# A change to a kernel

A Trainium2 kernel in raw Bass. Each change is traced through the code before it is run; then its result is given, and at the end why.

## The inputs

From the reference program:

~~~python
D_MODEL = 1024
BATCH = 1
SEQ = 256
DEPTH = 2
HEAD_DIM = 64
Q_BLOCK = 128
ROPE_THETA = 10000.0
NORM_EPS = 1e-6
A_HEADS = 8
A_KV_HEADS = 2
IDX_HEADS = 4
IDX_DIM = 64
DSA_TOPK = 256
B_HEADS = 8
B_KV_HEADS = 2
SWA_WINDOW = 128
C_HEADS = 8
C_KV_HEADS = 2
CMP_STRIDE = 16
CMP_LEN = 2 * CMP_STRIDE
CMP_HIDDEN = 128
SLC_BLOCK = 64
SLC_TOPN = 16
NSA_WINDOW = 512
D_HEADS = 8
Q_LORA = 256
KV_LORA = 128
NOPE_DIM = 64
ROPE_DIM = 32
V_DIM = 64
N_EVEN = (DEPTH + 1) // 2
N_ODD = DEPTH // 2
AB_SPLITS = (A_HEADS * HEAD_DIM, A_KV_HEADS * HEAD_DIM, A_KV_HEADS * HEAD_DIM, IDX_HEADS * IDX_DIM, IDX_DIM, IDX_HEADS, A_HEADS * HEAD_DIM, B_HEADS * HEAD_DIM, B_KV_HEADS * HEAD_DIM, B_KV_HEADS * HEAD_DIM, B_HEADS * HEAD_DIM)
AB_COLS = sum(AB_SPLITS)
AB_WIDTH = (A_HEADS + B_HEADS) * HEAD_DIM
CD_SPLITS = (C_HEADS * HEAD_DIM,) + (C_KV_HEADS * HEAD_DIM,) * 6 + (C_HEADS * 3, C_HEADS * HEAD_DIM, Q_LORA, KV_LORA, ROPE_DIM, D_HEADS * V_DIM)
DEPTH_2 = 1
N_MOD = 6
def setup_inputs(seed=0):
    out = dict(first_inputs(seed))
    for name, value in second_inputs(seed + 1).items():
        if name != "x":
            out[name + "_2"] = value
    return out
def setup_inputs(seed=0):
    import zlib
    import numpy as np
    out = dict(_drawn_inputs(seed))
    spreads = {}
    factors = {'a_qk_norm': 8.0,
     'a_kidx_norm': 3.982,
     'b_qk_norm': 8.0,
     'b_sinks': 64.0,
     'cd_norm': 4.69,
     'c_q_norm': 8.0,
     'c_k_norm': 8.0,
     'c_cmp_pe': 4.367,
     'd_q_lat_norm': 8.0,
     'd_kv_lat_norm': 7.853,
     'd_nope_norm': 8.0,
     'd_rope_norm': 8.0,
     'norm1_g_2': 40.739,
     'lambda_q1_2': 8.0,
     'lambda_k1_2': 8.0,
     'lambda_q2_2': 3.318,
     'lambda_k2_2': 8.0,
     'subln_g_2': 200.0,
     'pool_scale_2': 4.389,
     'norm2_g_2': 24.718,
     'b_router_group_2': 44.443,
     'b_router_expert_2': 48.363,
     'final_g_2': 25.505}
    for name, (base, spread) in spreads.items():
        noise = np.random.default_rng([zlib.crc32(name.encode()), seed]).standard_normal(out[name].shape)
        drawn = base * np.exp(spread * noise) if base else spread * noise
        out[name] = jnp.asarray(drawn.astype(out[name].dtype))
    for name, factor in factors.items():
        out[name] = (out[name] * factor).astype(out[name].dtype)
    return out
~~~

## The kernel

This version passes the check below. Parts that the changes do not touch are left out, as marked.

~~~python
import math
from contextlib import ExitStack
import numpy as np
import concourse.bass as bass
from concourse import mybir
P = 128
D = 1024
SEQ = 256
NT = SEQ // P
KD = D // P
HD = 64
NEG = -1.0e30
REMOVED = -3.0e38
EPS = 1e-6
TOPK_ROUNDS = min(256, SEQ // 4) // 8
N_CMP = SEQ // 16 - 1
NE = 32
FC = 4
CAP = 32
# ... lines 20 to 57 left out
SM, SM_N = offsets(SMALL_SIZES)
# ... lines 59 to 64 left out
def build(nc, x, ab_w, ab_out_w, cd_w, cmp_w1, cmp_w2, uq_w, ukv_w, cd_out_w, ada_w, ada_b, in_w, pool_mt, pool_w,
          router_w, out_w, norm_rows, gate_w, up_w, down_w, consts, smalls, out):
    F32, BF16, U8 = mybir.dt.float32, mybir.dt.bfloat16, mybir.dt.uint8
    ALU, ACT, AX = mybir.AluOpType, mybir.ActivationFunctionType, mybir.AxisListType
    ctx = ExitStack()
    with ctx:
# ... lines 71 to 88 left out
        def upto(name, n):
            return sem(name), before_stage.get(name, 0) + n
        def sem(name):
            name = stage_of.get(name, name)
            if name not in made:
                made[name] = ctx.enter_context(nc.semaphore("s_" + name))
            return made[name]
        ring = [sb(f"ring{i}", [P, SLOT]) for i in range(SLOTS)]
        X = sb("X", [P, NT, D])
        hT = sb("hT", [P, KD, SEQ])
        Y = sb("Y", [P, NT, AB_N])
        MOD = sb("MOD", [P, 6, D])
# ... lines 101 to 104 left out
        SMB = sb("SMB", [P, SM_N])
# ... lines 106 to 108 left out
        st = sb("st", [P, 64])
        st2 = sb("st2", [P, 64])
        rs = sb("rs", [P, 64])
        mhalf = sb("mhalf", [P, 64])
        mx = sb("mx", [P, 24 * 4])
# ... lines 114 to 125 left out
        rt = sb("rt", [P, NT, 5, 36])
        share = sb("share", [P, P])
        RW = sb("RW", [P, KD, 36])
        cs = sb("cs", [P, 2, KD])
        WT = sb("WT", [P, NT, NE])
        banks = ctx.enter_context(nc.psum_tensor("banks", [P, 8, 512], F32))
        bank = [banks[:, i, :] for i in range(8)]
        MK = sb("MK", [P, NT, NE])
        PM = sb("PM", [P, NT, NE])
        crowd = sb("crowd", [P, 1], mybir.dt.int32)
        zerob = sb("zerob", [P, 512], BF16)
        extra = sb("extra", [P, D])
        def const(name, rows=P):
            a, n = CO[name]
            return C[0:rows, a:a + n]
        def small(name, rows=P):
            a, n = SM[name]
            return SMB[0:rows, a:a + n]
        ident = const("ident")
# ... lines 145 to 162 left out
        def part(a, n, k=1):
            return qt_flat[:, a:a + n].rearrange("p (k n) -> p k n", k=k)
# ... lines 165 to 169 left out
        ones = qt_flat[:, 2688:2816]
# ... lines 171 to 173 left out
        SEL, SW, SWT = spare(0), spare(256), spare(512)
# ... lines 175 to 177 left out
        def add_cols(tag, w, total, some=None, k=KD):
# ... lines 179 to 239 left out
        hT_flat = hT[:, :, :].rearrange("p k n -> p (k n)")
# ... lines 241 to 298 left out
        def _(sp):
            def load_x(t):
                sp.dma_start(X[:, t, :], x[t * P:(t + 1) * P, :]).then_inc(sem(f"ld_x{t}"), 16)
            load_x(0)
            sp.dma_start(C[:, 0:P], consts[:, 0:P]).then_inc(sem("ld_id"), 16)
            sp.dma_start(SMB[:, 0:KD], smalls[:, 0:KD]).then_inc(sem("ld_col"), 16)
            load_x(1)
            for i, (name, parts, _) in enumerate(chunks):
                if name == "abin1":
                    sp.dma_start(C[:, P:CO_N], consts[:, P:CO_N]).then_inc(sem("ld_c"), 16)
                    sp.dma_start(SMB[:, KD:SM_N], smalls[:, KD:SM_N]).then_inc(sem("ld_s"), 16)
                if i >= SLOTS:
                    s, n = chunks[i - SLOTS][2]
                    sp.wait_ge(*upto(s, n))
                for off, n, k, src in parts:
                    dst = ring[i % SLOTS][:, off:off + n].rearrange("p (k n) -> p k n", k=k)
                    sp.dma_start(dst, src).then_inc(sem(f"slot{i % SLOTS}"), 16)
                if name == "abin5":
                    sp.dma_start(mod_flat[:, 0:3584], ada_b[:, 0:3584]).then_inc(sem("ld_b"), 16)
                    sp.dma_start(RW[:, :, :], router_w.rearrange("(p k) n -> p k n", k=KD)).then_inc(sem("ld_r"), 16)
                if name == "cdout1":
                    sp.wait_ge(*upto("dq_T", 8))
                    sp.dma_start(mod_flat[:, 3584:5120], ada_b[:, 3584:5120]).then_inc(sem("ld_b"), 16)
                if name == "win0":
                    sp.wait_ge(*upto("pv", U0[3]))
                    sp.dma_start(mod_flat[:, 5120:6144], ada_b[:, 5120:6144]).then_inc(sem("ld_b"), 16)
            srcs = [lambda e: gate_w[bass.ds(e, 1), :, :].rearrange("e (p k) f -> p (e k) f", k=KD),
                    lambda e: up_w[bass.ds(e, 1), :, :].rearrange("e (p k) f -> p (e k) f", k=KD),
                    lambda e: down_w[bass.ds(e, 1), :, :].rearrange("e (p c) n -> p (e c) n", c=FC)]
            def load_expert(j, e):
# ... lines 329 to 334 stand in the diff
                    sp.wait_ge(*upto("pv", U0[4]))
                    gate2 = gate_w[2:3, :, :].rearrange("e (p k) f -> p (e k) f", k=KD)
# ... lines 337 to 342 stand in the diff
            sp.wait_ge(*upto("moe_xn", NT))
            sp.dma_start(mod_flat[:, D:5 * D].rearrange("p (k n) -> p k n", k=KD), srcs[1](2)).then_inc(sem("ahead1"), 16)
            def load_pairs(slot_free):
# ... lines 346 to 351 left out
                with sp.Fori(2, NE // 2 - 1) as i:
# ... lines 353 to 358 left out
                for j in (2, 3, 4, 5):
                    slot_free(j, NE - 4 + j // 3)
                    load_expert(j, NE - 2 + j // 3)
            def load_gathered(j, e, freed_by):
                sp.wait_ge(*upto("g_down" if j % 3 == 2 else "g_gu", freed_by + 1))
                load_expert(j, e)
            def dense_free(j, e):
                if j % 3 < 2:
                    sp.wait_ge(*upto("gu_mm", e * FC + FC))
                else:
                    sp.wait_ge(*upto("down_mm", e + 1))
# ... lines 370 to 383 stand in the diff
                load_gathered(5, 3, 1)
                for j in (3, 4, 5):
                    load_gathered(j, 5, 1 if j == 3 else 3)
                for e in range(6, NE - 2):
                    for j in range(3):
                        load_gathered(3 * (e % 2) + j, e, e - 2)
                for e in (NE - 2, NE - 1):
                    for j in range(2):
                        load_gathered(3 * (e % 2) + j, e, e - 2)
                load_gathered(2, NE - 2, NE - 4)
                sp.wait_ge(*upto("g_down", NE - 2))
                down = srcs[2](NE - 1)
                for half in range(2):
                    sp.dma_start(ring[eslot(5)][:, 2048 * half:2048 * half + 2048].rearrange("p (k n) -> p k n", k=2),
# ... lines 398 to 400 left out
            for t in range(NT):
                for c in range(2):
                    sp.wait_ge(*upto("out", 2 * t + c + 1))
                    sp.dma_start(out[t * P:(t + 1) * P, 512 * c:512 * c + 512], X[:, t, 512 * c:512 * c + 512])\
                      .then_inc(sem("st"), 16)
            sp.wait_ge(*upto("st", 32 * NT))
# ... lines 407 to 413 left out
        def _(pool):
            pool.memset(mhalf[:, :], -0.5).then_inc(sem("half"), 1)
            pool.wait_ge(*upto("half", 1))
            for n, (name, a, k) in enumerate(ROOTS):
                r = N_CMP if name == "kc" else P
                pool.wait_ge(*upto("ms", n + 1))
                pool.tensor_tensor(rs[0:r, a:a + k], st2[0:r, a:a + k], mhalf[0:r, a:a + k], ALU.pow)\
                    .then_inc(sem("root"), 1)
                if name == "dh1":
                    for t in range(NT):
# ... lines 424 to 426 left out
                        pool.tensor_tensor(q3, q3, small("gain_dq").unsqueeze(1).to_broadcast([P, 8, 96]), ALU.mult)\
                            .then_inc(sem("l_gain"), 1)
                        pool.tensor_tensor(k3[:, :, 0:64], k3[:, :, 0:64],
                                           small("gain_dk").unsqueeze(1).to_broadcast([P, 8, 64]), ALU.mult)\
                            .then_inc(sem("l_gain"), 1)
        @block.scalar
# ... lines 433 to 438 stand in the diff
                if col is None:
                    act.activation(hT[:, 0:4, ts], bank[4 + 2 * t][:, :].rearrange("p (k n) -> p k n", k=4), ACT.Copy)\
                       .then_inc(sem(tag + "_Ta"), 1)
                    return
                a = SM[col][0]
                for k in range(4):
                    ins = act.activation(hT[:, k, ts], bank[4 + 2 * t][:, k * P:(k + 1) * P], ACT.Copy,
                                         scale=SMB[:, a + k:a + k + 1])
                ins.then_inc(sem(tag + "_Ta"), 1)
            def evac_cols(tag, total, own=None):
                for c in range(-(-total // 512)):
                    n = min(512, total - 512 * c)
# ... lines 451 to 459 left out
            def squares_of_x(name, t):
                sumsq(X[:, t, :], st[:, t:t + 1], name + "_ss", Y[:, t, D:2 * D])
            exps = [0]
            def exp_unit(u):
# ... lines 464 to 468 left out
                scale = 96 ** -0.5 if kind == "D" else 0.125
                for h in range(4):
                    act.activation(PB[:, u % 2, h * K:(h + 1) * K], score_of(u, h), ACT.Exp,
                                   bias=nmx[:, 4 * u + h:4 * u + h + 1], scale=scale,
                                   accum_out=sm[:, 4 * u + h:4 * u + h + 1]).then_inc(sem("exp"), 1)
                if kind == "B":
                    act.activation(sk[:, 4 * u:4 * u + 4], sk[:, 4 * u:4 * u + 4], ACT.Exp).then_inc(sem("sinkexp"), 1)
            def evac_PT(u):
# ... lines 477 to 481 left out
                act.activation(PTB[:, u % 2, 0:nb, :], banks[:, b:b + nb, :], ACT.Copy).then_inc(sem("ptA"), 1)
# ... lines 483 to 499 left out
            act.activation(cs[:, 1, :], small("c_col"), ACT.Silu).then_inc(sem("c_e"), 1)
# ... lines 501 to 506 left out
            def query_squares(c, t, squares):
                act.wait_ge(*upto("abin_mm", 2 * c + t + 1))
                act.activation(squares, bank[t][:, :], ACT.Square).then_inc(sem("ab_sq"), 1)
                take_ab(c, t)
            for t in range(NT):
                act.wait_ge(*upto("abin_mm", t + 1))
                act.activation(scrA[:, 512 + 64 * t:576 + 64 * t], bank[t][:, AB["ki"]:AB["ki"] + 64], ACT.Square,
                               accum_out=st[:, 32 * t:32 * t + 1])
# ... lines 515 to 517 left out
            for t in range(NT):
                act.wait_ge(*upto("abin_mm", t + 3))
                act.activation(scrA[:, 256 + P * t:384 + P * t], bank[t][:, 0:128], ACT.Square).then_inc(sem("ab_sq"), 1)
# ... lines 521 to 523 left out
            act.activation(QT[:, 10:12, :], bank[4][:, :], ACT.Copy).then_inc(sem("abi_Ta"), 1)
            act.wait_ge(*upto("abi_T", 2))
            act.activation(QT[:, 12, :], bank[5][:, 0:256], ACT.Copy).then_inc(sem("abi_Ta"), 1)
# ... lines 527 to 531 left out
            act.wait_ge(*upto("ms", ROOT["abk1"]))
# ... lines 533 to 535 left out
            act.activation(QT[:, 8:10, :], bank[4][:, :], ACT.Copy).then_inc(sem("abB_Ta"), 1)
            for i in range(2):
                act.wait_ge(*upto("abB_T", 2 + i))
                act.activation(QT[:, 4 + 2 * i:6 + 2 * i, :], bank[5 + i][:, :], ACT.Copy).then_inc(sem("abB_Ta"), 1)
# ... lines 540 to 542 left out
            for i in range(2):
                act.wait_ge(*upto("abA_T", 1 + i))
                act.activation(QT[:, 2 * i:2 * i + 2, :], bank[2 + i][:, :], ACT.Copy).then_inc(sem("abA_Ta"), 1)
# ... lines 546 to 572 left out
            act.activation(tmp[:, 0:128], bank[5][:, 0:128], ACT.Copy).then_inc(sem("cmp_c"), 1)
            def take_queries(t):
                act.wait_ge(*upto("cdin_mm", 4 + t + 1))
                act.activation(scrA[:, 1024 + 512 * t:1536 + 512 * t], bank[t][:, :], ACT.Square).then_inc(sem("qc_sq"), 1)
# ... lines 577 to 584 left out
            for half in range(2):
                act.wait_ge(*upto("ukv_mm", half + 1))
                b3 = bank[2 + half][:, :].rearrange("p (h d) -> p h d", h=4)
                act.activation(Dk[:, 0, :].rearrange("p (h d) -> p h d", h=8)[:, 4 * half:4 * half + 4, 0:64],
                               b3[:, :, 0:64], ACT.Copy).then_inc(sem("d_a"), 1)
                act.activation(Dv[:, 0, 256 * half:256 * half + 256].rearrange("p (h d) -> p h d", h=4),
                               b3[:, :, 64:128], ACT.Copy).then_inc(sem("d_a"), 1)
            act.wait_ge(*upto("kc_raw", 1))
            act.activation(kcv[0:N_CMP, 2, :], kcv[0:N_CMP, 0, :], ACT.Square).then_inc(sem("kc_sq"), 1)
            act.wait_ge(*upto("uq_mm", 1))
            act.activation(Dq[0][:, 0:512], bank[7][:, :], ACT.Copy).then_inc(sem("d_a"), 1)
            act.wait_ge(*upto("uq_mm", 2))
            for t in range(NT):
                act.activation(Dq[t][:, 512:768], bank[2][:, 256 * t:256 * t + 256], ACT.Copy).then_inc(sem("d_a"), 1)
            def square_latents(t):
                act.activation(Dsq[:, t, 0:768], Dq[t], ACT.Square).then_inc(sem("d_sq"), 1)
# ... lines 601 to 610 left out
            act.activation(QT[:, 4:6, :], bank[4][:, :], ACT.Copy).then_inc(sem("cdc_Ta"), 1)
            act.wait_ge(*upto("cdc_T", 3))
            act.activation(QT[:, 2:4, :], bank[7][:, :], ACT.Copy).then_inc(sem("cdc_Ta"), 1)
# ... lines 614 to 623 left out
            def turned_compressed():
                for t in range(NT):
                    act.wait_ge(*upto("c_T", t + 1))
                    act.activation(scrB[:, P * t:P * t + P], bank[4 + t][:, 0:P], ACT.Copy).then_inc(sem("c_Ta"), 1)
# ... lines 628 to 643 left out
            act.activation(lam[:, 2:4], lam[:, 0:2], ACT.Exp).then_inc(sem("lam_e"), 1)
            for t in range(NT):
                act.wait_ge(*upto("cdout_x", 3 + t))
                squares_of_x("e1", t)
                turned_rows("e1x", t)
            for c in evac_cols("win", 2048):
                pass
            for j in range(0, 4, 2):
                act.wait_ge(*upto("eq_T", j + 1))
                act.activation(QT[:, 2 * j:2 * j + 2, :], bank[4 + j % 4][:, :], ACT.Copy).then_inc(sem("eq_Ta"), 1)
            def heads_squared(t):
                act.wait_ge(*upto("post", U0[3] + 2 * t + 2))
                act.activation(Y[:, t, 2048:2560], Y[:, t, 0:512], ACT.Square)\
                   .then_inc(sem("esub_sq"), 1)
            attention(3, lambda u: heads_squared(0) if u == U0[3] + 2 else None)
# ... lines 659 to 673 stand in the diff
                    if c == 0 and not first:
                        act.wait_ge(*upto("hid", e * FC))
                    act.activation(sig[:, c, :], bank[c][:, 0:SEQ], ACT.Silu).then_inc(sem("hid_e"), 1)
            def take_tokens(q, half):
                act.wait_ge(*upto("g_x", 2 * q + half + 3))
                act.wait_ge(*upto("g_gu", 4 * q))
                act.activation(XG[:, 4 * half:4 * half + 4, :],
                               bank[3 * half][:, :].rearrange("p (k n) -> p k n", k=4), ACT.Copy).then_inc(sem("g_xc"), 1)
# ... lines 682 to 686 left out
            def take_hidden(e):
# ... lines 688 to 690 left out
                act.activation(HG, hidden_psum(e // 4)[:, 0:128], ACT.Copy).then_inc(sem("g_hc"), 1)
            act.wait_ge(*upto("g_x", 1))
            act.activation(GX[:, 0:512], bank[0][:, :], ACT.Copy).then_inc(sem("g_rowa"), 1)
            act.wait_ge(*upto("g_x", 3))
# ... lines 695 to 716 left out
        def _(v):
            count = {}
            def go(ins, name):
                ins.then_inc(sem(name), 1)
                count[name] = count.get(name, 0) + 1
            def link(ins, name="dve"):
                go(ins, name)
                v.wait_ge(*upto(name, count[name]))
            roots = [0]
            def means(k, scale, rws=P, a=0, eps=EPS):
                go(v.tensor_scalar(st2[0:rws, a:a + k], st[0:rws, a:a + k], scale, eps, ALU.mult, ALU.add), "ms")
            def rooted():
                roots[0] += 1
                v.wait_ge(*upto("root", roots[0]))
# ... lines 731 to 733 left out
            def turned_rows(tag, t, col=None):
                v.wait_ge(*upto(tag + "_T", 2 * t + 2))
                dst = hT[:, 4:8, t * P:(t + 1) * P]
                src = bank[5 + 2 * t][:, :].rearrange("p (k n) -> p k n", k=4)
                if col is None:
                    go(v.tensor_copy(dst, src), tag + "_Tv")
                else:
                    a = SM[col][0]
                    go(v.tensor_tensor(dst, src, bc_dim(SMB[:, a + 4:a + 8], 4, P), ALU.mult), tag + "_Tv")
# ... lines 743 to 756 left out
            def add_x(tag, j, gate=None, scale=None):
                c, t = j // 2, j % 2
                cols = slice(512 * c, 512 * c + 512)
                v.wait_ge(*upto(tag + "_mm", j + 1))
                src = bank[j % 4][:, :]
                if gate is not None:
                    link(v.tensor_tensor(tmp[:, :], src, MOD[:, gate, cols], ALU.mult))
                    src = tmp[:, :]
                link(v.tensor_tensor(X[:, t, cols], X[:, t, cols], src, ALU.add), tag + "_x")
                if scale is not None:
                    link(v.tensor_tensor(Y[:, t, cols], X[:, t, cols], MOD[:, scale, cols], ALU.mult))
            def add_and_norm(tag, name, turned, gate=None, rows_=None, col=None, beside=lambda n: None):
                scale = None if rows_ is None else rows_[0]
                for j in range(3):
                    add_x(tag, j, gate, scale)
                    beside(j)
                scale_x(name, 0, rows_)
                beside(3)
                turned_rows(turned, 0, col)
                beside(4)
                add_x(tag, 3, gate, scale)
                beside(5)
                scale_x(name, 1, rows_)
                beside(6)
                turned_rows(turned, 1, col)
# ... lines 782 to 799 left out
            def max_unit(u):
# ... lines 801 to 804 left out
                scale = 96 ** -0.5 if kind == "D" else 0.125
# ... lines 806 to 868 left out
            def weigh(c, ks=range(KD)):
                if ks[0] == 0:
                    arrived(v, f"ada{c}")
                    if c > 1:
                        v.wait_ge(*upto("ada_s", c - 1))
# ... lines 874 to 882 left out
            def ada(c):
                v.wait_ge(*upto("ada_s", c + 1))
# ... lines 885 to 1060 left out
                go(v.tensor_scalar(m0[:, 3:7], s0[:, 3:7], 1.0 / HD, EPS, ALU.mult, ALU.add), "ms")
# ... lines 1062 to 1233 left out
            for t in range(NT):
                v.wait_ge(*upto("pool_y", t + 1))
                go(v.tensor_tensor(Y[:, t, 512:1024], bank[6 + t][:, :], small("pool_scale"), ALU.mult), "pool_yv")
            attention(3, last_during, expert_rows)
# ... lines 1238 to 1288 stand in the diff
                with v.Fori(0, NE) as e:
                    for c in range(FC):
                        v.wait_ge(*upto("hid_e", e * FC + (c + 1)))
                        v.tensor_tensor(hid[:, c, :], sig[:, c, :], bank[c][:, SEQ:2 * SEQ], ALU.mult).then_inc(sem("hid"), 1)
                    v.wait_ge(*upto("down_mm", e + 1))
                    for j in range(4):
                        t, c = j // 2, j % 2
                        a = yacc[t][:, 512 * c:512 * c + 512]
                        v.scalar_tensor_tensor(out=a, in0=bank[4 + j][:, :], scalar=WT[:, t, bass.ds(e, 1)], in1=a,
                                               op0=ALU.mult, op1=ALU.add).then_inc(sem("acc"), 1)
                v.wait_ge(*upto("acc", 4 * NE))
            def quad(a, q):
                return a[:, :, 4 * q:4 * q + 4].unsqueeze(3).to_broadcast([P, NT, 4, CAP])
# ... lines 1302 to 1314 stand in the diff
            def hidden(e):
                v.wait_ge(*upto("g_sig", e + 1))
                if e > 0:
                    v.wait_ge(*upto("g_ht", e))
                v.tensor_tensor(HID, SIG, bank[1][64:128, 0:256], ALU.mult).then_inc(sem("g_hid"), 1)
            def outputs(e):
# ... lines 1321 to 1324 left out
                for c in range(4):
                    ins = v.tensor_tensor(YE[CAP * s:CAP * s + CAP, 256 * c:256 * c + 256], bank[2][CAP * c:CAP * c + CAP, 0:256],
                                          MOD[CAP * s:CAP * s + CAP, 5, 256 * c:256 * c + 256], ALU.mult)
                ins.then_inc(sem("g_ye"), 1)
            def turned(q):
                v.wait_ge(*upto("g_swt", q + 1))
# ... lines 1331 to 1349 stand in the diff
                for e in range(NE):
                    q = e // 4
                    if e < NE - 1:
                        hidden(e)
                    if e == NE - 2:
                        hidden(NE - 1)
                    if e % 4 == 0:
                        turned(q)
                        if q + 1 < QUADS:
                            select(q + 1)
                            spread(q + 1)
                    outputs(e)
                for t in range(NT):
                    o = slice(2 * t, 2 * t + 1)
                    v.wait_ge(*upto("sum_ss", 2 * t + 2))
                    go(v.tensor_scalar(st2[:, t:t + 1], st[:, o], st[:, 2 * t + 1:2 * t + 2], D * EPS, ALU.add, ALU.add), "ms")
                    rooted()
                    for c in range(2):
                        cols = slice(512 * c, 512 * c + 512)
                        v.scalar_tensor_tensor(out=X[:, t, cols], in0=bank[4 + 2 * t + c][:, :], scalar=rs[:, t:t + 1],
                                               in1=MOD[:, 0, cols], op0=ALU.mult, op1=ALU.mult).then_inc(sem("out"), 1)
# ... lines 1371 to 1386 left out
        def _(pe):
# ... lines 1388 to 1406 left out
            def rows_copied(tag, t):
                pe.wait_ge(*upto(tag + "_Ta", t + 1))
                pe.wait_ge(*upto(tag + "_Tv", t + 1))
# ... lines 1410 to 1427 left out
            def normed_rows(name, tag, chunk=None):
                def ready(t):
                    pe.wait_ge(*upto(name + "_xn", t + 1))
                    if t == 1 and chunk is not None:
                        pe.wait_ge(*upto("ada_v", chunk + 1))
                    turn_rows(tag, 0, t)
                    rows_copied(tag, t)
                return ready
# ... lines 1436 to 1522 left out
            def ada_sum(c):
# ... lines 1524 to 1526 left out
                pe.matmul(ada_bank(c)[:, :], share[:, :], ada_acc(c), start=True, stop=True).then_inc(sem("ada_s"), 1)
# ... lines 1528 to 1632 left out
            pe.matmul(bank[6][:, 0:64], tmp[:, 0:128], const("fold"), start=True, stop=True).then_inc(sem("cmp_t"), 1)
# ... lines 1634 to 1686 left out
            def compressed():
                pe.wait_ge(*upto("vc_own", 1))
                for t in range(NT):
                    pe.wait_ge(*upto("c_exp", t + 1))
                    pe.transpose(bank[4 + t][:, 0:P], tmp[:, P * t:P * t + P], ident).then_inc(sem("c_T"), 1)
# ... lines 1692 to 1746 left out
            def third_outputs(t):
                if t == 1:
                    pe.wait_ge(*upto("ada_v", 12))
                pe.wait_ge(*upto("esub", t + 1))
# ... lines 1751 to 1768 stand in the diff
                expert_landed(pe, e, s, i, 1)
                for c in range(FC):
                    if not first:
                        pe.wait_ge(*upto("hid", e * FC + (c - 3)))
                    for w, a in ((wg, 0), (wu, SEQ)):
                        for k in range(KD):
                            ins = pe.matmul(bank[c][:, a:a + SEQ], w(k)[:, c:512:FC], hT[:, k, :],
# ... lines 1776 to 1780 left out
                for c in range(FC):
                    pe.wait_ge(*upto("hid", e * FC + (c + 1)))
                    for j in range(4):
                        ins = pe.matmul(bank[4 + j][:, :], hid[:, c, (j // 2) * P:(j // 2 + 1) * P],
# ... lines 1785 to 1800 stand in the diff
                    for t in range(NT):
                        ins = pe.matmul(bank[3 * half][:, P * k:P * k + P], Y[:, t, 4 * half + k:D:KD], SEL[:, t, :],
                                        start=(t == 0), stop=(t == NT - 1))
                ins.then_inc(sem("g_x"), 1)
# ... lines 1805 to 1859 left out
            def turn_spread(q):
                pe.wait_ge(*upto("g_sw", q + 1))
                pe.wait_ge(*upto("g_xc", q * 2 + 1))
                for t in range(NT):
                    ins = pe.transpose(bank[0][:, P * t:P * t + P], SW[:, t, :], ident)
                ins.then_inc(sem("g_swt"), 1)
            def add_outputs(q, last=False):
                pe.wait_ge(*upto("g_swc", q + 1))
                pe.wait_ge(*upto("g_ye", q * 4 + 4))
                for j in range(4):
                    ins = pe.matmul(bank[4 + j][:, :], SWT[:, j // 2, :], YE[:, 512 * (j % 2):512 * (j % 2) + 512],
                                    start=False, stop=last)
                    if last:
# ... lines 1873 to 1885 stand in the diff
                    for k in range(4):
                        ins = pe.transpose(bank[3 * half][:, P * k:P * k + P], GX[:, 4 * half + k:D:KD], ident)
                    ins.then_inc(sem("g_x"), 1)
            def four_experts(q):
                for s in range(4):
# ... lines 1891 to 1897 left out
                        gather(q + 1, s - 1)
                    turn_hidden(q, s)
# ... lines 1900 to 1906 stand in the diff
                four_experts(0)
                with pe.Fori(1, QUADS - 1) as q:
                    four_experts(q)
# ... lines 1910 to 2008 left out
~~~

## The check

Each version is built for the chip and then run in the instruction-level simulator with its race detector on. The run must end, and the outputs must be finite and agree with the reference within bounds. A version can fail by a data race, a semaphore race, a deadlock, NaN or inf, wrong values, a read of memory that it has not written, or a refusal by the build. The simulator fills memory that was never written with NaN and refuses most reads of bytes that still belong to an earlier tile. The race detector takes semaphore waits and drains, with what follows from them, as order. Queue order serves between TensorE's matmuls and transposes, except in the row-tile case below; on another engine it does not order a compute instruction's write after an earlier compute instruction's read, whatever the distance. It also counts as data races, when nothing orders them, two engines on one PSUM bank and 32-partition quadrant, reads included; two matmuls from different row tiles of one tiling mode into one bank and quadrant; and two Pool instructions in which different Q7 cores both read or both write the same 16 partitions, the cores being counted from each operand's start partition. A wait on an engine's compute instruction covers its earlier compute instructions. Most reads of SBUF or PSUM bytes last written under another tensor's name are refused, padding included.

## Change 1, to the kernel above

~~~diff
--- before.py
+++ after.py
@@ -329,6 +329,7 @@
                 k = KD if j % 3 < 2 else FC
                 sp.dma_start(ring[eslot(j)][:, :].rearrange("p (k n) -> p k n", k=k), srcs[j % 3](e))\
                   .then_inc(sem(f"slot{eslot(j)}"), 16)
+            gate3, down2 = srcs[0](3), srcs[2](2)
             for j in range(6):
                 if j == 4:
                     sp.wait_ge(*upto("pT", U0[4]))
@@ -337,6 +338,12 @@
                     for half, dst in enumerate((scrA, scrB)):
                         sp.dma_start(dst.rearrange("p (k n) -> p k n", k=4), gate2[:, 4 * half:4 * half + 4, :])\
                           .then_inc(sem("ahead0"), 16)
+                    sp.dma_start(Y[:, :, D:2 * D].rearrange("p t (k n) -> p t k n", k=2),
+                                 gate3[:, 4:8, :].rearrange("p (t k) n -> p t k n", t=2)).then_inc(sem("ahead3"), 16)
+                    sp.wait_ge(*upto("ada_s", 12))
+                    sp.dma_start(extra[:, :].unsqueeze(1), down2[:, 3:4, :]).then_inc(sem("ahead2"), 16)
+                    sp.wait_ge(*upto("esub", 2))
+                    sp.dma_start(SMB[:, KD:KD + D].unsqueeze(1), down2[:, 2:3, :]).then_inc(sem("ahead2"), 16)
                 s, n = chunks[NFRONT - SLOTS + j][2]
                 sp.wait_ge(*upto(s, n))
                 load_expert(j, j // 3)
@@ -370,14 +377,9 @@
             sp.wait_ge(*upto("flag", 1))
             crowded = sp.value_load(crowd[0:1, 0:1], min_val=0, max_val=1)
             with sp.If(crowded == 0):
-                gate3, down2 = srcs[0](3), srcs[2](2)
+                sp.dma_start(hT_flat.rearrange("p (k n) -> p k n", k=4), gate3[:, 0:4, :]).then_inc(sem("ahead3"), 16)
                 sp.wait_ge(*upto("x_in", 2))
                 sp.dma_start(X[:, :, :], down2[:, 0:2, :]).then_inc(sem("ahead2"), 16)
-                sp.dma_start(SMB[:, KD:KD + D].unsqueeze(1), down2[:, 2:3, :]).then_inc(sem("ahead2"), 16)
-                sp.dma_start(extra[:, :].unsqueeze(1), down2[:, 3:4, :]).then_inc(sem("ahead2"), 16)
-                sp.dma_start(hT_flat.rearrange("p (k n) -> p k n", k=4), gate3[:, 0:4, :]).then_inc(sem("ahead3"), 16)
-                sp.dma_start(Y[:, :, D:2 * D].rearrange("p t (k n) -> p t k n", k=2),
-                             gate3[:, 4:8, :].rearrange("p (t k) n -> p t k n", t=2)).then_inc(sem("ahead3"), 16)
                 for j in range(3):
                     load_gathered(j, 4, 0)
                 load_gathered(4, 3, 1)
@@ -433,6 +435,16 @@
         def _(act):
             def sumsq(src, dst, name, scratch):
                 act.activation(scratch, src, ACT.Square, accum_out=dst).then_inc(sem(name), 1)
+            def turned_last(t, half):
+                act.wait_ge(*upto("mx_T", 2 * t + half + 1))
+                act.activation(hT[:, 4 * half:4 * half + 4, t * P:(t + 1) * P],
+                               bank[6 * t + half][:, :].rearrange("p (k n) -> p k n", k=4), ACT.Copy)\
+                   .then_inc(sem("mx_Tv" if half else "mx_Ta"), 1)
+            def last_squares(t, c):
+                n = 2 * t + c
+                act.wait_ge(*upto("wout_x", 2 * c + t + 1))
+                act.activation(part((1024, 1536, 2816, 3328)[n], 512)[:, 0, :], X[:, t, 512 * c:512 * c + 512], ACT.Square, scale=1.0 / 32,
+                               accum_out=st[:, n:n + 1]).then_inc(sem("moe_ss"), 1)
             def turned_rows(tag, t, col=None):
                 act.wait_ge(*upto(tag + "_T", 2 * t + 1))
                 ts = slice(t * P, (t + 1) * P)
@@ -659,15 +671,18 @@
             turned_rows("em", 0)
             heads_squared(1)
             turned_rows("em", 1)
-            for t in range(NT):
-                act.wait_ge(*upto("wout_x", 3 + t))
-                squares_of_x("moe", t)
-                turned_rows("mx", t)
-            act.wait_ge(*upto("r_g", 1))
-            for t in range(NT):
-                act.activation(rt[:, t, 1, 0:4], rt[:, t, 1, 0:4], ACT.Exp, accum_out=rt[:, t, 4, 0:1]).then_inc(sem("r_ge"), 1)
-            act.wait_ge(*upto("r_e", 1))
-            act.activation(rt[:, :, 2, 0:8], rt[:, :, 2, 0:8], ACT.Exp).then_inc(sem("r_ee"), 1)
+            last_squares(0, 0)
+            last_squares(1, 0)
+            last_squares(0, 1)
+            turned_last(0, 0)
+            last_squares(1, 1)
+            turned_last(1, 0)
+            turned_last(1, 1)
+            act.wait_ge(*upto("r_n", 1))
+            for t in range(NT):
+                act.activation(rt[:, t, 3, 16:20], rt[:, t, 1, 0:4], ACT.Exp, bias=rt[:, t, 4, 8:9],
+                               accum_out=rt[:, t, 4, 0:1]).then_inc(sem("r_e"), 1)
+                act.activation(rt[:, t, 2, 0:32], rt[:, t, 0, 4:36], ACT.Exp, bias=rt[:, t, 4, 9:10]).then_inc(sem("r_e"), 1)
             def silu_gates(e, first=False):
                 for c in range(FC):
                     act.wait_ge(*upto("gu_mm", e * FC + (c + 1)))
@@ -1238,51 +1253,63 @@
             turned_rows("em", 0)
             heads_normed(1)
             turned_rows("em", 1)
-            add_and_norm("wout", "moe", "mx", gate=2, rows_=(4, 3))
-            rank = const("rank")
             go(v.memset(ones, 1.0), "ones")
             go(v.memset(zerob[:, :], 0.0), "ones")
-            def each(ap, n):
-                return ap.unsqueeze(2).to_broadcast([P, NT, n])
-            def first_best(vals, n, hot, sc):
-                link(v.tensor_reduce(st[:, 0:2], vals, AX.X, ALU.max))
-                link(v.tensor_tensor(sc, vals, each(st[:, 0:2], n), ALU.is_equal))
-                link(v.tensor_tensor(sc, sc, rank[:, 0:n].unsqueeze(1).to_broadcast([P, NT, n]), ALU.mult))
-                link(v.tensor_reduce(st[:, 2:4], sc, AX.X, ALU.max))
-                link(v.tensor_tensor(hot, sc, each(st[:, 2:4], n), ALU.is_equal))
-            for t in range(NT):
+            go(v.memset(rt[:, :, 1, 4:8], REMOVED), "dve")
+            link(v.memset(rt[:, :, 1, 8:24], -REMOVED))
+            def last_norm(t):
+                v.wait_ge(*upto("moe_ss", 3 + t))
+                go(v.tensor_scalar(st2[:, t:t + 1], st[:, 2 * t:2 * t + 1], st[:, 2 * t + 1:2 * t + 2], EPS, ALU.add, ALU.add), "ms")
+                rooted()
+                go(v.scalar_tensor_tensor(out=Y[:, t, 0:D], in0=Y[:, t, 0:D], scalar=rs[:, t:t + 1],
+                                          in1=MOD[:, 3, :], op0=ALU.mult, op1=ALU.add), "moe_xn")
+            def choose_experts(t):
+                groups, logits, mark = rt[:, t, 1, 0:4], rt[:, t, 0, 4:36], rt[:, t, 2, 0:32]
+                best_group, best_two, top = rt[:, t, 1, 8:16], rt[:, t, 1, 16:24], rt[:, t, 1, 24:32]
+                by_group = logits.rearrange("p (g e) -> p g e", g=4)
                 v.wait_ge(*upto("route_mm", t + 1))
-                link(v.tensor_tensor(rt[:, t, 0, :], bank[t][:, 0:36], small("b_router"), ALU.add))
-            lg, ghot = rt[:, :, 0, :], rt[:, :, 3, 0:4]
-            first_best(lg[:, :, 0:4], 4, ghot, rt[:, :, 4, 4:8])
-            link(v.tensor_tensor(rt[:, :, 1, 0:4], lg[:, :, 0:4], each(st[:, 0:2], 4), ALU.subtract), "r_g")
-            el, masked = rt[:, :, 2, 0:8], rt[:, :, 0, 4:36].rearrange("p t (g e) -> p t g e", g=4)
-            link(v.tensor_tensor(masked, masked, ghot.unsqueeze(3).to_broadcast([P, NT, 4, 8]), ALU.mult))
-            link(v.tensor_reduce(el, masked.rearrange("p t g e -> p t e g"), AX.X, ALU.add))
-            hot1, hot2 = rt[:, :, 3, 8:16], rt[:, :, 3, 16:24]
-            first_best(el, 8, hot1, rt[:, :, 4, 8:16])
-            link(v.scalar_tensor_tensor(out=rt[:, :, 4, 16:24], in0=hot1, scalar=REMOVED, in1=el, op0=ALU.mult, op1=ALU.add))
-            link(v.tensor_tensor(el, el, each(st[:, 0:2], 8), ALU.subtract), "r_e")
-            first_best(rt[:, :, 4, 16:24], 8, hot2, rt[:, :, 4, 24:32])
-            def by_group(out, vals):
-                return v.tensor_tensor(out[:, :, :].rearrange("p t (g e) -> p t g e", g=4),
-                                       vals.unsqueeze(2).to_broadcast([P, NT, 4, 8]),
-                                       ghot.unsqueeze(3).to_broadcast([P, NT, 4, 8]), ALU.mult)
-            link(v.tensor_tensor(hot1, hot1, hot2, ALU.add))
-            go(by_group(MK, hot1), "mk")
-            v.wait_ge(*upto("r_ge", 2))
-            v.wait_ge(*upto("r_ee", 1))
-            link(v.tensor_tensor(hot2, hot1, el, ALU.mult))
-            link(v.tensor_reduce(st[:, 4:6], hot2, AX.X, ALU.add))
-            link(v.tensor_tensor(st[:, 4:6], st[:, 4:6], rt[:, :, 4, 0], ALU.mult))
-            link(v.reciprocal(st[:, 6:8], st[:, 4:6]))
-            link(v.tensor_tensor(hot2, hot2, each(st[:, 6:8], 8), ALU.mult))
-            link(by_group(WT, hot2))
+                go(v.tensor_tensor(logits, bank[2 + t][:, 4:36], small("b_router")[:, 4:36], ALU.add), "dve")
+                link(v.tensor_tensor(groups, bank[2 + t][:, 0:4], small("b_router")[:, 0:4], ALU.add))
+                link(v.tensor_reduce(best_group[:, 0:1], groups, AX.X, ALU.max))
+                link(v.match_replace(rt[:, t, 3, 0:8], best_group, rt[:, t, 1, 0:8], REMOVED))
+                link(v.tensor_scalar(rt[:, t, 3, 8:12], rt[:, t, 3, 0:4], 0.5 * REMOVED, NEG, ALU.is_gt, ALU.mult))
+                link(v.tensor_tensor(by_group, by_group, rt[:, t, 3, 8:12].unsqueeze(2).to_broadcast([P, 4, 8]), ALU.add))
+                link(v.max(top, logits))
+                link(v.tensor_copy(best_two[:, 0:2], top[:, 0:2]))
+                link(v.match_replace(mark, best_two, logits, REMOVED))
+                link(v.tensor_scalar(MK[:, t, :], mark, 0.5 * REMOVED, None, ALU.is_lt), "mk")
+                link(v.tensor_scalar(PM[:, t, :], MK[:, t, :], 1.0e6, -1.0e6, ALU.mult, ALU.add))
+            def place(t):
+                v.wait_ge(*upto("place", t + 1))
+                link(v.tensor_tensor(PM[:, t, :], PM[:, t, :], bank[2 * t][:, NE * t:NE * t + NE], ALU.add))
+                v.tensor_tensor(SEL[:, t, :].rearrange("p (s n) -> p s n", s=4),
+                                const("iota").unsqueeze(1).to_broadcast([P, 4, CAP]),
+                                PM[:, t, 0:4].unsqueeze(2).to_broadcast([P, 4, CAP]), ALU.is_equal).then_inc(sem("g_sel"), 1)
+            def weights_of_experts():
+                v.wait_ge(*upto("r_e", 4))
+                total, inverse = rt[:, :, 4, 10:11], rt[:, :, 4, 11:12]
+                link(v.tensor_tensor(WT[:, :, :], rt[:, :, 2, 0:32], MK[:, :, :], ALU.mult))
+                link(v.tensor_reduce(rt[:, :, 4, 10], WT[:, :, :], AX.X, ALU.add))
+                link(v.tensor_tensor(total, total, rt[:, :, 4, 0:1], ALU.mult))
+                link(v.reciprocal(inverse, total))
+                link(v.tensor_tensor(WT[:, :, :], WT[:, :, :], inverse.to_broadcast([P, NT, NE]), ALU.mult))
+            for j in range(3):
+                add_x("wout", j, 2, 4)
+            last_norm(0)
+            add_x("wout", 3, 2, 4)
+            v.wait_ge(*upto("mx_T", 2))
+            go(v.tensor_copy(hT[:, 4:8, 0:P], bank[1][:, :].rearrange("p (k n) -> p k n", k=4)), "mx_Tv")
+            last_norm(1)
+            choose_experts(0)
+            place(0)
+            choose_experts(1)
+            place(1)
             iota = const("iota")
             def add_experts(t):
                 v.wait_ge(*upto("gated", 2 * t + 2))
                 v.tensor_tensor(X[:, t, :], X[:, t, :], yacc[t], ALU.add).then_inc(sem("res"), 1)
             def dense_experts():
+                v.wait_ge(*upto("ahead3", 16))
                 for t in range(NT):
                     v.memset(yacc[t], 0.0).then_inc(sem("yz"), 1)
                 v.wait_ge(*upto("yz", NT))
@@ -1302,13 +1329,12 @@
             def by_expert(a):
                 return a.rearrange("p t (s n) -> p t s n", s=4)
             def select(q):
-                if q > 0:
-                    v.wait_ge(*upto("g_x", 2 * q + 2))
-                    v.wait_ge(*upto("g_sw", q))
+                v.wait_ge(*upto("g_x", 2 * q + 2))
+                v.wait_ge(*upto("g_sw", q))
                 v.tensor_tensor(by_expert(SEL), iota.unsqueeze(1).unsqueeze(1).to_broadcast([P, NT, 4, CAP]), quad(PM, q),
                                 ALU.is_equal).then_inc(sem("g_sel"), 1)
             def spread(q):
-                v.wait_ge(*upto("g_sel", q + 1))
+                v.wait_ge(*upto("g_sel", q + 2))
                 if q > 0:
                     v.wait_ge(*upto("g_swt", q))
                 v.tensor_tensor(by_expert(SW), by_expert(SEL), quad(WT, q), ALU.mult).then_inc(sem("g_sw"), 1)
@@ -1331,19 +1357,15 @@
                 if q > 0:
                     v.wait_ge(*upto("g_add", q))
                 v.tensor_copy(SWT, bank[0][:, 0:256].rearrange("p (t n) -> p t n", t=NT)).then_inc(sem("g_swc"), 1)
-            v.wait_ge(*upto("mk", 1))
-            v.wait_ge(*upto("place", 3))
-            link(v.scalar_tensor_tensor(out=PM[:, :, :], in0=bank[2][:, 0:2 * NE].rearrange("p (t e) -> p t e", t=NT),
-                                        scalar=1.0, in1=MK[:, :, :], op0=ALU.add, op1=ALU.mult))
-            link(v.tensor_scalar(PM[:, :, :], PM[:, :, :], -1.0, None, ALU.add))
-            select(0)
-            spread(0)
             link(v.tensor_reduce(st[:, 0:1], bank[2][:, 2 * NE:3 * NE], AX.X, ALU.max))
             go(v.tensor_scalar(crowd[:, :], st[:, 0:1], CAP + 0.5, None, ALU.is_gt), "flag")
+            go(v.tensor_scalar(rt[:, :, 4, 8:10], rt[:, :, 1, 8:25:16], -1.0, None, ALU.mult), "r_n")
             v.wait_ge(*upto("g_x", 2))
             go(v.tensor_copy(GX[:, 512:1024], bank[1][:, :]), "g_rows")
+            weights_of_experts()
             v.wait_ge(*upto("g_x", 4))
             go(v.tensor_copy(XG[:, 4:8, :], bank[3][:, :].rearrange("p (k n) -> p k n", k=4)), "g_xv")
+            spread(0)
             v.wait_ge(*upto("flag", 1))
             crowded = v.value_load(crowd[0:1, 0:1], min_val=0, max_val=1)
             with v.If(crowded == 0):
@@ -1751,18 +1773,27 @@
                 turn_rows("em", 0, t)
                 rows_copied("em", t)
             project("wout", D, third_outputs)
-            rows_ready = normed_rows("moe", "mx")
-            for t in range(NT):
-                rows_ready(t)
+            def turn_last(t):
+                pe.wait_ge(*upto("moe_xn", t + 1))
+                for half in range(2):
+                    for k in range(4):
+                        ins = pe.transpose(bank[6 * t + half][:, k * P:(k + 1) * P], Y[:, t, 4 * half + k:D:KD], ident)
+                    ins.then_inc(sem("mx_T"), 1)
+            def keep_residual(t, c):
+                pe.wait_ge(*upto("wout_x", 3 + t))
+                return pe.matmul(bank[4 + 2 * t + c][:, :], ident, X[:, t, 512 * c:512 * c + 512], start=True, stop=False)
+            def route(t):
+                rows_copied("mx", t)
                 pe.wait_ge(*upto("ld_r", 16))
                 for k in range(KD):
-                    ins = pe.matmul(bank[t][:, 0:36], hT[:, k, t * P:(t + 1) * P], RW[:, k, :],
+                    ins = pe.matmul(bank[2 + t][:, 0:36], hT[:, k, t * P:(t + 1) * P], RW[:, k, :],
                                     start=(k == 0), stop=(k == KD - 1))
                 ins.then_inc(sem("route_mm"), 1)
-                pe.wait_ge(*upto("wout_x", 3 + t))
-                for c in range(2):
-                    ins = pe.matmul(bank[4 + 2 * t + c][:, :], ident, X[:, t, 512 * c:512 * c + 512], start=True, stop=False)
-                ins.then_inc(sem("x_in"), 1)
+            turn_last(0)
+            keep_residual(0, 0)
+            keep_residual(0, 1).then_inc(sem("x_in"), 1)
+            route(0)
+            turn_last(1)
             def expert(e, s, i, first):
                 wg, wu, wd = [expert_weight(e, s, j) for j in range(3)]
                 expert_landed(pe, e, s, i, 0)
@@ -1785,16 +1816,20 @@
                                         wd(c)[:, 512 * (j % 2):512 * (j % 2) + 512],
                                         start=(c == 0), stop=(c == FC - 1))
                 ins.then_inc(sem("down_mm"), 1)
-            pe.wait_ge(*upto("ones", 2))
-            pe.wait_ge(*upto("mk", 1))
             before = const("before")
-            pe.matmul(bank[2][:, 0:NE], before, MK[:, 0, :], start=True, stop=True).then_inc(sem("place"), 1)
-            pe.matmul(bank[2][:, NE:2 * NE], before, MK[:, 1, :], start=True, stop=False)
-            pe.matmul(bank[2][:, NE:2 * NE], ones, MK[:, 0, :], start=False, stop=True).then_inc(sem("place"), 1)
-            pe.matmul(bank[2][:, 2 * NE:3 * NE], ones, MK[:, 0, :], start=True, stop=False)
-            pe.matmul(bank[2][:, 2 * NE:3 * NE], ones, MK[:, 1, :], start=False, stop=True).then_inc(sem("place"), 1)
+            def place_first():
+                pe.wait_ge(*upto("mk", 1))
+                pe.matmul(bank[0][:, 0:NE], before, MK[:, 0, :], start=True, stop=True).then_inc(sem("place"), 1)
+            def count_first():
+                pe.wait_ge(*upto("ones", 2))
+                pe.matmul(bank[2][:, NE:2 * NE], ones, MK[:, 0, :], start=True, stop=False)
+                pe.matmul(bank[2][:, 2 * NE:3 * NE], ones, MK[:, 0, :], start=False, stop=False)
+            def place_second():
+                pe.wait_ge(*upto("mk", 2))
+                pe.matmul(bank[2][:, NE:2 * NE], before, MK[:, 1, :], start=False, stop=False)
+                pe.matmul(bank[2][:, 2 * NE:3 * NE], ones, MK[:, 1, :], start=False, stop=True).then_inc(sem("place"), 1)
             def gather(q, half):
-                pe.wait_ge(*upto("g_sel", q + 1))
+                pe.wait_ge(*upto("g_sel", q + 2))
                 if half == 0:
                     pe.wait_ge(*upto("g_swc", q))
                 for k in range(4):
@@ -1873,13 +1908,14 @@
                         ins.then_inc(sem("sums"), 1)
                 if not last:
                     ins.then_inc(sem("g_add"), 1)
-            def gather_rows():
-                pe.wait_ge(*upto("g_sel", 1))
+            def gather_rows(t):
+                pe.wait_ge(*upto("g_sel", t + 1))
                 for half in range(2):
-                    for t in range(NT):
-                        ins = pe.matmul(bank[half][:, :], SEL[:, t, :], Y[:, t, 512 * half:512 * half + 512],
-                                        start=(t == 0), stop=(t == NT - 1))
-                    ins.then_inc(sem("g_x"), 1)
+                    ins = pe.matmul(bank[half][:, :], SEL[:, t, :], Y[:, t, 512 * half:512 * half + 512],
+                                    start=(t == 0), stop=(t == NT - 1))
+                    if t == NT - 1:
+                        ins.then_inc(sem("g_x"), 1)
+            def turn_gathered():
                 pe.wait_ge(*upto("g_rowa", 1))
                 pe.wait_ge(*upto("g_rows", 1))
                 for half in range(2):
@@ -1900,7 +1936,15 @@
                     if last_quad(q) and s == 2:
                         gate_up(q, 3)
                     down(q, s)
-            gather_rows()
+            place_first()
+            route(1)
+            count_first()
+            gather_rows(0)
+            place_second()
+            gather_rows(1)
+            keep_residual(1, 0)
+            turn_gathered()
+            keep_residual(1, 1).then_inc(sem("x_in"), 1)
             pe.wait_ge(*upto("flag", 1))
             crowded = pe.value_load(crowd[0:1, 0:1], min_val=0, max_val=1)
             with pe.If(crowded == 0):
~~~

### Trace

1. The diff, in order.
- SP: `gate3, down2` are defined early. At j == 4 it adds DMAs into `Y[:, :, D:2 * D]` (`ahead3`), `extra` (after `ada_s` 12) and `SMB[:, KD:KD + D]` (after `esub` 2), the last two on `ahead2`.
- SP inside the If: only the `hT_flat` half of gate3 and the `X` load remain.
- Act: `turned_last` (banks 6t+half, `mx_Ta`/`mx_Tv`), `last_squares` (QT parts, `st[:, 0:4]`, `moe_ss`) and new exponentials (`r_n`, `r_e`).
- DVE: earlier memsets, `last_norm`, `choose_experts`, `place` and `weights_of_experts`; a dense wait on `ahead3`; `select`/`spread` counts shifted by one; the old placing block removed.
- PE: `turn_last`, `keep_residual`, `route` (bank 2+t), placing split over banks 0 and 2, `gather_rows(t)`, `turn_gathered`, and a new order.

2. Early Y load. Could Y columns 1024:2048 still be live? The printed SP line waits for `pv` U0[4], so attention's reads are complete. The pooling matmuls finished earlier, because DVE waits on `pool_y` before `attention(3, ...)`. The later scratch use of these columns in `squares_of_x("moe", t)` is gone. The last norm's rows, written later, are `Y[:, t, 0:D]`. The heads' squares lie at 2048:2560. In the dense branch `yacc` may share the bytes; `v.wait_ge(*upto("ahead3", 16))` covers that, since only one DMA posts there. In the gathered branch the total is still 32.

3. `extra` and `SMB`. `ada_s` 12 follows all twelve adaLN sums, which is the accumulators' last PE read. `ahead2` totals 48 as before. Both new waits stand before `load_expert(4)`. `esub` 2 needs no expert weights and every front chunk was issued earlier, so no cycle closes there.
Who reads SMB after `esub` 2? `small("pool_scale")` is read before attention 3, and third-stage head norms precede `esub`. But `choose_experts` still reads `small("b_router")`, which nothing orders before this DMA. It is safe only if b_router lies past column 1032. `SMALL_SIZES` is left out, so this stays open.

4. Squares and norm. Act runs (0,0), (1,0), (0,1), (1,1) with `wout_x` waits 1, 2, 3, 4, and n = 0, 2, 1, 3. At `moe_ss` 3, `st[0]` and `st[1]` are done; at 4, `st[2]` and `st[3]`. Scale 1/32 squared is 1/1024, so the sum plus EPS is the mean form. Two `ms` increments meet two roots, as before, and the old column for t was also `st2[:, t:t+1]`. The scratch parts end at 3840 and miss `ones` (2688:2816). Later writers of those parts follow `moe_xn` and hence `moe_ss`.
`ones` is memset after DVE's em row copies, so after attention 3's reads.

5. Turning rows. `turn_last(0)` writes banks 0 and 1 after `moe_xn` 1, which follows add_x 0 to 2. `turn_last(1)` writes banks 6 and 7, whose em rows were copied before wout's matmuls for t=1. `mx_T` reaches 4.
`mx_Tv` has two producers: DVE for t=0, Act for t=1. Can Act's increment meet the wait for 1? Act needs `mx_T` 4, which PE posts after `route(0)` has passed `mx_Tv` 1. The increments are ordered, and this is no semaphore race.
`keep_residual(0, c)` uses banks 4 and 5 after `wout_x` 3. For t=1 it overwrites 6 and 7 after `route(1)` waited for both copies.

6. PE and DVE interleave.
- `route(0)` writes bank 2, already read by add_x 2. DVE reads it and posts `mk` 1.
- `place_first` writes bank 0, whose turned rows Act had copied (`mx_Ta` 1). `place(0)` reads it and posts `g_sel` 1.
- `route(1)` writes bank 3, after add_x 3 because `mx_Tv` 1 follows it on DVE. Then `count_first` overwrites bank 2 columns 32:64; DVE's read of 0:36 was covered by `mk` 1.
- `gather_rows(0)` writes banks 0 and 1 after `g_sel` 1. `place_second` needs `mk` 2, which needs `route_mm` 2, already issued. `place(1)` needs `place` 2, then `gather_rows(1)` needs `g_sel` 2.
No cycle: each wait points at an instruction ahead of its waiter's dependants.

7. Written bits in bank 2. Is `start=False` on 64:96 seeing stale bits from the old contents? The Trainium skill's PSUM page says a first matmul clears bits over the whole bank in its quadrants. The preceding start=True on 32:64 covers all 128 partitions, so 64:96 overwrites and then accumulates. 32:64 gets ones·MK0 + before·MK1, as before. Gather accumulation in banks 0 and 1 spans other banks' matmuls only.

8. Choosing. Row 1 columns 4:8 hold -3e38 and 8:24 hold 3e38, linked. The group maximum replaces column 8; `match_replace` marks exactly one group in row 3. `is_gt` then times NEG gives -1e30 for the other groups and 0 for the chosen one. `max` over 32 gives the top eight; the top two go to 16:18 and the other six slots stay 3e38, matching nothing. MK is 1 where mark < -1.5e38, and -1e30 does not pass. PM is 0 or -1e6 before the rank is added, so unselected entries never equal iota. t=0 reads bank 0 0:32, t=1 bank 2 32:64, matching the writers. Every input of these steps was written first.

9. Weights. `8:25:16` picks columns 8 and 24, the group and expert maxima, negated into 4,8 and 4,9. Act writes row 3 16:20, sum 4,0 and row 2 0:32, with `r_e` 4 in all; mark was read earlier under a link. exp(-1e30) is 0, finite. WT = e·MK / (sum·group sum), the old formula. DVE posts `r_n` before waiting on `g_x` 2 and `r_e` 4. Act posts `r_e` before its own `g_x` waits, so no cycle.

10. Counts. `g_sel` is 1, 2 from `place`, 3 from `select(1)`: gather(1) waits 3 and spread(0) waits 2. `g_x` is 1, 2 from `gather_rows(1)` and 3, 4 from `turn_gathered`; `select(1)` waits 4. The `flag` step follows DVE's bank 2 read, so later PE writes there are ordered.

11. Late loads. `flag` follows `place` 2, which follows `route(1)` on PE, so hT is free for gate3. `x_in` 2 follows `moe_xn` 2, hence `moe_ss` 4, so Act, DVE and PE have finished with X. MOD rows 1 to 4 are loaded after `moe_xn` 2, after their last reads. `stage_of` and `before_stage` are left out, so changed totals for `moe_ss`, `mk` or `r_e` cannot be checked if those names share a semaphore.

12. Weighing. No printed line shows a fault. The riskiest new access is the SMB load beside the read of `small("b_router")`: `esub` 2 closes all earlier readers, but only the unseen offset closes this one. If it overlaps, a data race comes first. The shared `mx_Tv` is closed by `turned_last`'s wait on `mx_T` 4. The forecast is a pass, with the offset as the main reservation.

Verdict before the run: it passes the check (chance of passing: 73 in 100).

### Result

The version passed the check. It also gave the right result on a Trainium2 chip.

## Why change 1 passed

A near version failed with a data race:

~~~text
PsumBankConflict: PSUM bank conflict (core 0): DVE READ(banks) and the earlier PE WRITE(banks) both use PSUM bank 2, partitions 0-31, and nothing orders them: the earlier instruction is PE instruction #1149 and engine DVE is only synchronized with PE instructions through #1140.
Prior Instruction I-4552 :  PE Matmult wait:S[s_ones]>=2 out=[dt.float32@banks_set+1056:[[4096, 128], [1, 32]]] in=[dt.float32@MK_set:[[64, 128], [1, 32]], dt.float32@QT_set+2688:[[4096, 128], [1, 128]]] start_tensor_calc=False stop_tensor_calc=False tile_size=(128, 128) tile_position=(0, 0) 
[cut]
~~~

From that version to this one:

~~~diff
--- before.py
+++ after.py
@@ -1282,5 +1282,5 @@
             def place(t):
                 v.wait_ge(*upto("place", t + 1))
-                link(v.tensor_tensor(PM[:, t, :], PM[:, t, :], bank[2][:, NE * t:NE * t + NE], ALU.add))
+                link(v.tensor_tensor(PM[:, t, :], PM[:, t, :], bank[2 * t][:, NE * t:NE * t + NE], ALU.add))
                 v.tensor_tensor(SEL[:, t, :].rearrange("p (s n) -> p s n", s=4),
                                 const("iota").unsqueeze(1).to_broadcast([P, 4, CAP]),
@@ -1820,12 +1820,12 @@
             def place_first():
                 pe.wait_ge(*upto("mk", 1))
-                pe.matmul(bank[2][:, 0:NE], before, MK[:, 0, :], start=True, stop=True).then_inc(sem("place"), 1)
+                pe.matmul(bank[0][:, 0:NE], before, MK[:, 0, :], start=True, stop=True).then_inc(sem("place"), 1)
             def count_first():
                 pe.wait_ge(*upto("ones", 2))
-                pe.matmul(bank[2][:, NE:2 * NE], ones, MK[:, 0, :], start=False, stop=False)
+                pe.matmul(bank[2][:, NE:2 * NE], ones, MK[:, 0, :], start=True, stop=False)
                 pe.matmul(bank[2][:, 2 * NE:3 * NE], ones, MK[:, 0, :], start=False, stop=False)
             def place_second():
                 pe.wait_ge(*upto("mk", 2))
-                pe.matmul(bank[2][:, NE:2 * NE], before, MK[:, 1, :], start=False, stop=True)
+                pe.matmul(bank[2][:, NE:2 * NE], before, MK[:, 1, :], start=False, stop=False)
                 pe.matmul(bank[2][:, 2 * NE:3 * NE], ones, MK[:, 1, :], start=False, stop=True).then_inc(sem("place"), 1)
             def gather(q, half):
~~~

The easiest place to break is PE running ahead of DVE on bank 2. `place(0)` waits only for `place` 1, and PE then goes through `route(1)` to `count_first`, whose only own wait is `ones` 2.

In the near version `place(0)` read bank 2. The message names the PE matmul that waits `S[s_ones]>=2` and writes at offset 1056 = 2·512 + 32, which is bank 2, column 32: the first matmul of `count_first`. The DVE read is likely that `place(0)` add. The columns differ, but the message and the PSUM page both make the rule bank and quadrant.

Here `place_first` writes bank 0 and `place(0)` reads `bank[2 * t]`. PE's next write to bank 0 is `gather_rows(0)`, held by `g_sel` 1, which DVE posts after the linked add. DVE's earlier bank 2 read of the logits is covered by `mk` 1. `place(1)` reads bank 2 after `place` 2, posted by PE's last matmul there before `flag`.

The move also took away the `start=True` that had cleared bank 2. `route(0)` set bits on columns 0:36, so `count_first` now begins with `start=True`; otherwise columns 32:36 would likely add onto old logits (not run).

The trace in hindsight. Step 6 decided it: it put `place(0)` on bank 0, closed `gather_rows(0)` by `g_sel` 1, and covered the logits read before `count_first` by `mk` 1. Step 7 justified the clearing matmul. Step 12 ranked the SMB load as riskiest, while the near version's run shows that bank 2 was the tight spot. Step 3's doubt rested on the left-out `SMALL_SIZES`; the pass indicates that b_router does not overlap columns 8:1032 of SMB. Step 11's doubt about shared semaphore totals, from the left-out `stage_of` and `before_stage`, also showed no fault in the run.

To carry over. When PE work is reordered so that DVE reads one small result while PE continues, list PE's next writes to that bank, whatever the columns, and find the wait that holds each. When a matmul moves to another bank, check which remaining matmul still clears the old bank's written bits.
